# A change to a kernel

A Trainium2 kernel in Tile. Each change is traced through the code before it is run; then its result is given, and at the end why.

## The inputs

From the reference program:

~~~python
D_MODEL = 1024
BATCH = 1
SEQ = 512
DEPTH = 1
MEM_LEN = 256
EPS = 1e-6
GDN_HEADS = 4
GDN_DK = 128
GDN_DV = 128
GDN_CONV = 4
GDN_CHUNK = 64
QK_A = GDN_HEADS * GDN_DK
V_A = GDN_HEADS * GDN_DV
QKV_A = 2 * QK_A + V_A
CONV_CH = 512
CONV_K = 31
XA_HEADS = 4
XA_DH = 128
XA_W = XA_HEADS * XA_DH
N_BRANCH = 3
FFN_DIM = 2816
FFN_CONV = 3
IN_DIM = QKV_A + GDN_HEADS + GDN_HEADS + V_A + 2 * CONV_CH + XA_W + N_BRANCH * D_MODEL
kernel_name = "hybrid_gdn_conformer_xattn_block"
_drawn_inputs = setup_inputs
def setup_inputs(seed: int = 0) -> dict:
    key = jax.random.key(seed)
    ks = jax.random.split(key, 32)
    f32 = jnp.float32
    L = DEPTH
    def nrm(k, shape, fan_in):
        return jax.random.normal(k, shape, f32) * (fan_in ** -0.5)
    def gain(k, shape):
        return 1.0 + 0.02 * jax.random.normal(k, shape, f32)
    def bias(k, shape):
        return 0.02 * jax.random.normal(k, shape, f32)
    dt = jnp.exp(jax.random.uniform(ks[5], (L, GDN_HEADS), f32, math.log(1e-3), math.log(1e-1)))
    return {
        'x': jax.random.normal(ks[0], (BATCH, SEQ, D_MODEL), f32),
        'mem': jax.random.normal(ks[1], (BATCH, MEM_LEN, D_MODEL), f32),
        'norm_mix': gain(ks[2], (L, D_MODEL)),
        'w_in': nrm(ks[3], (L, D_MODEL, IN_DIM), D_MODEL),
        'gdn_conv_w': nrm(ks[4], (L, GDN_CONV, QKV_A), GDN_CONV),
        'gdn_dt_bias': dt + jnp.log(-jnp.expm1(-dt)),
        'gdn_a_log': jnp.log(jax.random.uniform(ks[6], (L, GDN_HEADS), f32, 1.0, 16.0)),
        'gdn_norm': gain(ks[7], (L, GDN_DV)),
        'w_gdn_out': nrm(ks[8], (L, V_A, D_MODEL), V_A),
        'cc_glu_b': bias(ks[9], (L, 2 * CONV_CH)),
        'cc_dw_w': nrm(ks[10], (L, CONV_K, CONV_CH), CONV_K),
        'cc_dw_b': bias(ks[11], (L, CONV_CH)),
        'cc_ln_w': gain(ks[12], (L, CONV_CH)),
        'cc_ln_b': bias(ks[13], (L, CONV_CH)),
        'w_cc_out': nrm(ks[14], (L, CONV_CH, D_MODEL), CONV_CH),
        'mem_norm': gain(ks[15], (L, D_MODEL)),
        'w_mem_kv': nrm(ks[16], (L, D_MODEL, 2 * XA_W), D_MODEL),
        'w_xa_out': nrm(ks[17], (L, XA_W, D_MODEL), XA_W),
        'gate_b': bias(ks[18], (L, N_BRANCH * D_MODEL)),
        'w_o': nrm(ks[19], (L, D_MODEL, D_MODEL), D_MODEL),
        'norm_ffn': gain(ks[20], (L, D_MODEL)),
        'w_up': nrm(ks[21], (L, D_MODEL, 2 * FFN_DIM), D_MODEL),
        'ffn_dw_w': nrm(ks[22], (L, FFN_CONV, FFN_DIM), FFN_CONV),
        'ffn_dw_b': bias(ks[23], (L, FFN_DIM)),
        'w_down': nrm(ks[24], (L, FFN_DIM, D_MODEL), FFN_DIM),
        'norm_final': gain(ks[25], (D_MODEL,)),
    }
def setup_inputs(seed=0):
    import zlib
    import numpy as np
    out = dict(_drawn_inputs(seed))
    spreads = {}
    factors = {'norm_mix': 4.114,
     'gdn_norm': 8.0,
     'cc_glu_b': 32.901,
     'cc_dw_b': 23.786,
     'cc_ln_w': 58.944,
     'cc_ln_b': 64.0,
     'mem_norm': 8.0,
     'gate_b': 8.0,
     'norm_ffn': 13.792,
     'ffn_dw_b': 19.186,
     'norm_final': 7.821}
    for name, (base, spread) in spreads.items():
        noise = np.random.default_rng([zlib.crc32(name.encode()), seed]).standard_normal(out[name].shape)
        drawn = base * np.exp(spread * noise) if base else spread * noise
        out[name] = __import__('jax').numpy.asarray(drawn.astype(out[name].dtype))
    for name, factor in factors.items():
        out[name] = (out[name] * factor).astype(out[name].dtype)
    return out
~~~

## The kernel

This version passes the check below.

~~~python
from collections import deque
from contextlib import ExitStack
import numpy as np
import concourse.bass as bass
import concourse.tile as tile
from concourse import mybir
from concourse._compat import with_exitstack
F32 = mybir.dt.float32
F32R = mybir.dt.float32r
AF = mybir.ActivationFunctionType
ALU = mybir.AluOpType
AX = mybir.AxisListType
P = 128
S = 512
LAG = 2
POOLC = (5, 6)
POOLX = ()
XQ = 4
WARM = 10
NSLOT = 72
D = 1024
KD = D // P
M = 256
H = 4
NT = S // P
F = 2816
NJ = F // P
EPS = 1e-6
SCALE = 128.0 ** -0.5
NEG = -1e30
_VEC = [("nmix", KD), ("nmem", KD), ("gconv", 12 * 4), ("gnorm", 1), ("glub", 8), ("dww", 4 * 31), ("dwb", 4),
        ("lnw", 4), ("lnb", 4), ("gateb", 24), ("nffn", KD), ("fdw", NJ * 3), ("fdb", NJ), ("nfin", KD),
        ("dt", H), ("alog", H), ("wab", KD * 8)]
VOFF, _o = {}, 0
for _n, _w in _VEC:
    VOFF[_n] = (_o, _w)
    _o += _w
NVEC = _o
_CM = [("ident", P), ("cum", P), ("suf", P), ("one", P), ("mid", P), ("neg", P), ("blk", P), ("par", 64), ("sel8", 8), ("sel4", 4), ("fold", 8)]
COFF, _o = {}, 0
for _n, _w in _CM:
    COFF[_n] = (_o, _w)
    _o += _w
NCM = _o
@with_exitstack
def hybrid_kernel(ctx: ExitStack, tc: tile.TileContext, xT, memT, wall, vecs, cms, yT):
    nc = tc.nc
    PS = bass.MemoryType.PSUM
    const = ctx.enter_context(tc.tile_pool(name="const", bufs=1))
    tp = ctx.enter_context(tc.tile_pool(name="tp", bufs=1))
    wraw = ctx.enter_context(tc.tile_pool(name="wraw", bufs=4))
    wsp = ctx.enter_context(tc.tile_pool(name="wsp", bufs=4))
    cp = ctx.enter_context(tc.tile_pool(name="cp", bufs=1))
    dp = ctx.enter_context(tc.tile_pool(name="dp", bufs=1, space=bass.MemoryType.DRAM))
    psm = ctx.enter_context(tc.tile_pool(name="psm", bufs=3, space=PS))
    psg = ctx.enter_context(tc.tile_pool(name="psg", bufs=4, space=PS))
    pss = ctx.enter_context(tc.tile_pool(name="pss", bufs=1, space=PS))
    ctx.enter_context(tc.manual_schedule(engines={mybir.EngineType.PE, mybir.EngineType.SP}))
    uid = [0]
    def nm(p):
        uid[0] += 1
        return f"{p}{uid[0]}"
    slots = deque(range(NSLOT))
    owner = {}
    low = [99]
    def T(shape=(P, S), dt=F32, n="t"):
        i = slots.popleft()
        low[0] = min(low[0], len(slots))
        t = tp.tile(list(shape), dt, name=nm(n), tag=f"slot{i}")
        owner[t.tensor.name] = i
        return t
    def free(*ts):
        for t in ts:
            slots.append(owner.pop(t.tensor.name))
    def C(shape, dt=F32, n="c"):
        return cp.tile(list(shape), dt, name=nm(n))
    def MM():
        return psm.tile([P, S], F32, name=nm("mm"), tag="mm")
    def G(shape=(P, S)):
        return psg.tile(list(shape), F32, name=nm("g"), tag="g")
    def SM(shape):
        return pss.tile(list(shape), F32, name=nm("sm"), tag="sm")
    V, A, G_, PE = nc.vector, nc.scalar, nc.gpsimd, nc.tensor
    def f(t):
        return t.bitcast(F32)
    def sl(t):
        return slice(t * P, (t + 1) * P)
    phases = {}
    def act(ph, out, in_, func, **kw):
        i = A.activation(out, in_, func, **kw)
        for j in phases.get(ph - 1, ()):
            tc.add_manual_dep(i.ins, j.ins.name,
                              mybir.DependencyInfo(mybir.DependencyClass.NoSync, mybir.DependencyReason.DATA),
                              reason="table phase")
        phases.setdefault(ph, []).append(i)
    def MNE(o, i, w):
        V.tensor_scalar(o, i, w, None, op0=ALU.mult)
    def split(src, hi, lo, scale=None, eng=V):
        if scale is None:
            A.copy(hi, src)
            eng.tensor_tensor(lo, src, f(hi), op=ALU.subtract)
        else:
            A.activation(hi, src, AF.Copy, scale=scale)
            V.scalar_tensor_tensor(lo, src, scale, f(hi), op0=ALU.mult, op1=ALU.subtract)
    def run(main, *bgs):
        cnt = [0.0] * len(bgs)
        for _ in main:
            for i, (g, period) in enumerate(bgs):
                cnt[i] += 1
                while cnt[i] >= period:
                    cnt[i] -= period
                    next(g, None)
    def drain(g):
        n = 0
        for _ in g:
            n += 1
        if n: print("drained", n)
    def chain(*gs):
        for g in gs:
            yield from g
    def rr(*gs):
        gs = list(gs)
        while gs:
            for g in list(gs):
                try:
                    next(g)
                    yield
                except StopIteration:
                    gs.remove(g)
    def pause(n):
        for _ in range(n):
            yield
    vec = const.tile([P, NVEC], F32, name="vec")
    cm = const.tile([P, NCM], F32, name="cm")
    mraw = [T((P, 2, M), n="mraw") for _ in range(4)]
    nc.sync.dma_start(vec[:, :2 * KD], vecs[:, :2 * KD])
    def vc(n, i=0, w=1):
        o = VOFF[n][0]
        return vec[:, o + i:o + i + w]
    def cmat(n):
        o, w = COFF[n]
        return cm[:, o:o + w]
    ident = cmat("ident")
    ones = const.tile([P, 1], F32, name="ones")
    V.memset(ones, 1.0)
    mhalf = const.tile([P, 16], F32, name="mhalf")
    G_.memset(mhalf, -0.5)
    warm = T(n="warm")
    V.memset(warm, 1.0)
    act(0, warm[:, :1], ones, AF.Exp)
    ps = G()
    for _ in range(WARM):
        PE.matmul(ps[:, :P], warm[:, P:2 * P], warm[:, :P], start=True, stop=True)
    free(warm)
    chunks = {}
    state = [0]
    AHEAD = 4
    pos = [4 * KD]
    def fetch(upto):
        while state[0] < min(upto, wall.shape[0]):
            c = state[0]
            raw = wraw.tile([P, 8 * P], F32, name=nm("raw"), tag="raw")
            n = 4 * P if c < 2 else 8 * P
            for o in range(0, 8 * P, n):
                nc.sync.dma_start(raw[:, o:o + n], wall[c][:, o:o + n])
            hi = wsp.tile([P, 8 * P], F32R, name=nm("whi"), tag="whi")
            lo = wsp.tile([P, 8 * P], F32R, name=nm("wlo"), tag="wlo")
            for o in range(0, 8 * P, n):
                c_ = slice(o, o + n)
                split(raw[:, c_], hi[:, c_], lo[:, c_], eng=G_ if c in POOLC else V)
            chunks[c] = (hi, lo)
            state[0] += 1
    def wtile(i, n=1):
        fetch(i // 8 + AHEAD)
        hi, lo = chunks[i // 8]
        o = (i % 8) * P
        return hi[:, o:o + n * P], lo[:, o:o + n * P]
    last = [None]
    def proj(ps, xh, xl, at=None):
        n = len(xh)
        for k in range(n):
            hi, lo = wtile(pos[0] if at is None else at + k)
            if at is None:
                pos[0] += 1
            PE.matmul(ps, hi, xh[k], start=(k == 0), stop=False)
            PE.matmul(ps, hi, xl[k], start=False, stop=False)
            last[0] = PE.matmul(ps, lo, xh[k], start=False, stop=(k == n - 1))
            yield
    def paced(ins):
        tc.add_manual_dep(ins.ins, last[0].ins.name,
                          mybir.DependencyInfo(mybir.DependencyClass.NoSync, mybir.DependencyReason.DATA),
                          reason="pace")
    def colsum(ps, sqs, ts):
        for t in ts:
            for i, s in enumerate(sqs):
                PE.matmul(ps[:, t:t + 1], s[:, sl(t)], ones, start=(i == 0), stop=(i == len(sqs) - 1))
    def invroot(dst, src, scale):
        n = dst.shape[1]
        t = C((P, n))
        V.tensor_scalar(t, src, float(scale), EPS, op0=ALU.mult, op1=ALU.add)
        G_.tensor_tensor(dst, t, mhalf[:, :n], op=ALU.pow)
    def bcast(ps, r, nt):
        for t in range(nt):
            PE.matmul(ps[:, sl(t)], r[:, t:t + 1].to_broadcast([P, P]), ident, start=True, stop=True)
    def rows(src, nt, nq, rt):
        hl = C((P, nt, 2 * nq), F32R)
        V.tensor_copy(hl[:, :, :nq], src)
        V.tensor_tensor(hl[:, :, nq:], src, f(hl[:, :, :nq]), op=ALU.subtract)
        yield from pause(1)
        ps = SM((P, S))
        for t in range(nt):
            PE.transpose(ps[:2 * nq, sl(t)], f(hl[:, t]), ident)
        A.copy(rt, ps[:2 * nq, :nt * P])
        yield
    def squares(tiles, add):
        acc = None
        for t in tiles:
            s = T(n="sq")
            A.activation(s, t, AF.Square)
            if acc is not None:
                add.tensor_tensor(s, s, acc, op=ALU.add)
                free(acc)
            acc = s
        return acc
    x = [T(n="x") for _ in range(KD)]
    mn = [T((P, 2, M), n="mn") for _ in range(4)]
    mh = [T((P, 2, M), F32R, n="mh") for _ in range(4)]
    ml = [T((P, 2, M), F32R, n="ml") for _ in range(4)]
    def load_mem(i):
        nc.sync.dma_start(mraw[i], memT[:, 2 * i:2 * i + 2])
        for k in range(2):
            MNE(mn[i][:, k], mraw[i][:, k], vc("nmem", 2 * i + k))
        split(mn[i], mh[i], ml[i])
    load_mem(0)
    fetch(1)
    load_mem(1)
    fetch(2)
    load_mem(2)
    load_mem(3)
    for k in range(KD):
        nc.sync.dma_start(x[k], xT[:, k])
        if k == XQ:
            fetch(3)
    nc.sync.dma_start(vec[:, 2 * KD:], vecs[:, 2 * KD:])
    nc.sync.dma_start(cm, cms)
    fetch(6)
    msq = squares([m.rearrange("p a b -> p (a b)") for m in mraw], G_)
    G_.tensor_tensor(msq[:, :M], msq[:, :M], msq[:, M:], op=ALU.add)
    free(*mraw)
    rm, rx = C((P, 2)), C((P, NT))
    rmb = T((P, M), n="rmb")
    hh, hl = [], []
    def memnorm():
        yield from pause(6)
        ps = SM((P, 2))
        colsum(ps, [msq], range(2))
        free(msq)
        invroot(rm, ps, 1.0 / D)
        yield from pause(5)
        ps = G((P, M))
        bcast(ps, rm, 2)
        V.tensor_copy(rmb, ps)
        yield
    def xnorm():
        xsq = [squares(x[:4], V), squares(x[4:], V)]
        yield from pause(11)
        ps = SM((P, NT))
        colsum(ps, xsq, range(NT))
        free(*xsq)
        invroot(rx, ps, 1.0 / D)
        yield from pause(2)
        ps = G()
        bcast(ps, rx, NT)
        for k in range(KD):
            t = T(n="h")
            V.scalar_tensor_tensor(t, x[k], vc("nmix", k), ps, op0=ALU.mult, op1=ALU.mult)
            a, b = T(dt=F32R, n="hh"), T(dt=F32R, n="hl")
            split(t, a, b, eng=G_ if k in POOLX else V)
            free(t, x[k])
            hh.append(a)
            hl.append(b)
        yield
    km = [(T((P, 2, M), F32R, n="kmh"), T((P, 2, M), F32R, n="kml")) for _ in range(2)]
    vm = [(T(dt=F32R, n="vmh"), T(dt=F32R, n="vml")) for _ in range(2)]
    def mem_kv():
        vps = [MM(), MM()]
        for k in range(KD):
            wh, wl = wtile(4 * k, 4)
            for m in range(2):
                a, b = mh[k // 2][:, k % 2, sl(m)], ml[k // 2][:, k % 2, sl(m)]
                PE.matmul(vps[m], a, wh, start=(k == 0), stop=False)
                PE.matmul(vps[m], a, wl, start=False, stop=False)
                PE.matmul(vps[m], b, wh, start=False, stop=(k == KD - 1))
                yield
        for m in range(2):
            t = T(n="vm")
            A.activation(t, vps[m], AF.Copy, scale=rm[:, m:m + 1])
            split(t, *vm[m], eng=G_)
            free(t)
        for h in range(H):
            ps = MM()
            yield from proj(ps[:, :M], [mh[k // 2][:, k % 2] for k in range(KD)],
                            [ml[k // 2][:, k % 2] for k in range(KD)])
            t = T((P, M), n="km")
            V.tensor_tensor(t, ps[:, :M], rmb, op=ALU.mult)
            split(t, *(a[:, h % 2] for a in km[h // 2]), eng=G_)
            free(t)
        free(rmb, *mn, *mh, *ml)
    wab = [T((P, 4, P), F32R, n="wab") for _ in range(2)]
    for i in range(2):
        wv = vc("wab", 32 * i, 32).rearrange("p (k c) -> p k c", c=8)
        G_.memset(f(wab[i]), 0.0)
        A.copy(wab[i][:, :, :8], wv)
        V.tensor_tensor(wab[i][:, :, 8:16], wv, f(wab[i][:, :, :8]), op=ALU.subtract)
    gm, gx = memnorm(), xnorm()
    next(gx)
    run(mem_kv(), (gm, 1), (gx, 1))
    drain(gx)
    def C16():
        return C((P, NT, H))
    beta = C16()
    edec = C((P, 3, NT, H))
    eg, ekd, egl = edec[:, 0], edec[:, 1], edec[:, 2]
    dec = [T((P, H, P), n="dec") for _ in range(NT)]
    grow = T((16, S), F32R, n="grow")
    sel8 = const.tile([16, 8], F32R, name="sel8")
    V.tensor_copy(sel8, cmat("sel8")[:16])
    sel4 = const.tile([8, 4], F32R, name="sel4")
    V.tensor_copy(sel4, cmat("sel4")[:8])
    ps_ab = MM()
    def rep(ap):
        return ap.unsqueeze(1).to_broadcast([P, NT, H])
    def proj_ab():
        for k in range(KD):
            w = wab[k // 4][:, k % 4]
            PE.matmul(ps_ab, w, hh[k], start=(k == 0), stop=False)
            PE.matmul(ps_ab, w, hl[k], start=False, stop=(k == KD - 1))
        free(*wab)
    def decay():
        abT = T((16, S), n="abT")
        V.tensor_copy(abT, ps_ab[:16])
        yield from pause(2)
        ps = SM((P, NT, 8))
        for t in range(NT):
            PE.matmul(ps[:, t], abT[:, sl(t)], cmat("fold")[:16], start=True, stop=True)
        free(abT)
        sa, sb, sc, sd = C16(), C16(), C16(), C16()
        ab = C((P, NT, 8))
        V.tensor_copy(ab, ps)
        ealog = C((P, H))
        act(0, ealog, vc("alog", 0, H), AF.Exp)
        V.tensor_tensor(sa, ab[:, :, :H], rep(vc("dt", 0, H)), op=ALU.add)
        V.scalar_tensor_tensor(sb, sa, -1.0, sa, op0=ALU.mult, op1=ALU.max)
        act(0, sb, sb, AF.Exp, scale=-1.0)
        V.tensor_scalar(sc, sb, 1.0, None, op0=ALU.add)
        V.scalar_tensor_tensor(sb, sc, -1.0, sb, op0=ALU.add, op1=ALU.subtract)
        V.reciprocal(sd, sc)
        V.tensor_tensor(sb, sb, sd, op=ALU.mult)
        act(0, sc, sc, AF.Ln)
        V.tensor_tensor(sc, sc, sb, op=ALU.subtract)
        V.scalar_tensor_tensor(sa, sa, 0.0, sc, op0=ALU.max, op1=ALU.add)
        V.scalar_tensor_tensor(sa, sa, -1.0, rep(ealog), op0=ALU.mult, op1=ALU.mult)
        act(0, beta, ab[:, :, H:], AF.Exp, scale=-1.0)
        V.tensor_scalar(beta, beta, 1.0, None, op0=ALU.add)
        V.reciprocal(beta, beta)
        yield from pause(8)
        ps = SM((P, 4, NT, H))
        for i, n in enumerate(("cum", "suf", "one", "mid")):
            PE.matmul(ps[:, i], cmat(n), sa, start=True, stop=True)
        act(0, edec, ps[:, :3], AF.Exp)
        mg = C((P, NT, 8))
        V.tensor_copy(mg[:, :, :H], ps[:, 3])
        V.tensor_copy(mg[:, :, H:], eg)
        yield from pause(3)
        yield from rows(mg, NT, 8, grow)
        yield from pause(2)
        for h in range(H):
            ps = G()
            PE.matmul(ps, sel8[:, h:h + 1].to_broadcast([16, P]), grow, start=True, stop=True)
            for t in range(NT):
                V.scalar_tensor_tensor(dec[t][:, h], ps[:, sl(t)], mg[:, t, h:h + 1], cmat("neg"),
                                       op0=ALU.subtract, op1=ALU.add)
            yield
        for t in range(NT):
            act(0, dec[t], dec[t], AF.Exp)
    qc = []
    def proj_qc():
        for h in range(H):
            ps = MM()
            yield from proj(ps, hh, hl)
            qh, ql = T(dt=F32R, n="qch"), T(dt=F32R, n="qcl")
            split(ps, qh, ql)
            qc.append((qh, ql))
    och, ocl = [None] * H, [None] * H
    pps = []
    def scores(hp):
        for t in range(NT):
            ps = G((P, 2, M))
            for i in range(2):
                qh, ql = qc[2 * hp + i]
                kh, kl = km[hp]
                PE.matmul(ps[:, i], qh[:, sl(t)], kh[:, i], start=True, stop=False)
                PE.matmul(ps[:, i], qh[:, sl(t)], kl[:, i], start=False, stop=False)
                PE.matmul(ps[:, i], ql[:, sl(t)], kh[:, i], start=False, stop=True)
            nmx = C((P, 2))
            V.tensor_reduce(nmx, ps, axis=AX.X, op=ALU.max)
            V.tensor_scalar(nmx, nmx, -SCALE, None, op0=ALU.mult)
            e, z = T((P, 2, M), n="e"), C((P, 2))
            for i in range(2):
                act(0, e[:, i], ps[:, i], AF.Exp, scale=SCALE, bias=nmx[:, i:i + 1], accum_out=z[:, i:i + 1])
            V.reciprocal(z, z)
            for i in range(2):
                V.tensor_scalar(e[:, i], e[:, i], z[:, i:i + 1], None, op0=ALU.mult)
            pps.append(e)
            yield
        free(*km[hp], *qc[2 * hp], *qc[2 * hp + 1])
    def mixmem(hp):
        for i in range(2):
            h = 2 * hp + i
            pT = [(T(dt=F32R, n="pTh"), T(dt=F32R, n="pTl")) for _ in range(2)]
            for m in range(2):
                ps = G()
                for t in range(NT):
                    PE.transpose(ps[:, sl(t)], pps[hp * NT + t][:, i, sl(m)], ident)
                split(ps, *pT[m])
                yield
            yield
            ps = G()
            for m in range(2):
                (vh, vl), (ph, pl) = vm[m], pT[m]
                PE.matmul(ps, vh[:, sl(h)], ph, start=(m == 0), stop=False)
                PE.matmul(ps, vh[:, sl(h)], pl, start=False, stop=False)
                PE.matmul(ps, vl[:, sl(h)], ph, start=False, stop=(m == 1))
            och[h], ocl[h] = T(dt=F32R, n="och"), T(dt=F32R, n="ocl")
            split(ps, och[h], ocl[h])
            for a in pT:
                free(*a)
            yield
        free(*pps[hp * NT:(hp + 1) * NT])
        if hp:
            for a in vm:
                free(*a)
    proj_ab()
    gd = decay()
    run(proj_qc(), (gd, 1))
    drain(gd)
    u, cc = [], []
    def proj_glu(part):
        for c in range(4):
            ps = MM()
            yield from proj(ps, hh, hl)
            t = T(n="u")
            if part == 0:
                A.activation(t, ps, AF.Identity, bias=vc("glub", c))
                u.append(t)
            else:
                act(1, t, ps, AF.Sigmoid, bias=vc("glub", 4 + c))
                V.tensor_tensor(u[c], u[c], t, op=ALU.mult)
                free(t)
    def conv31():
        for c in range(4):
            a = T(n="cc")
            cc.append(a)
            V.tensor_scalar(a, u[c], vc("dww", c * 31 + 30), vc("dwb", c), op0=ALU.mult, op1=ALU.add)
            yield
            for s in range(1, 31):
                paced(V.scalar_tensor_tensor(a[:, s:], u[c][:, :S - s], vc("dww", c * 31 + 30 - s), a[:, s:],
                                             op0=ALU.mult, op1=ALU.add))
                yield
            free(u[c])
    ga = chain(scores(0), scores(1), mixmem(0), mixmem(1))
    run(proj_glu(0), (ga, 1))
    drain(ga)
    run(proj_glu(1))
    def proj_conv(dst, c0):
        for c in range(c0, c0 + 4):
            ps = MM()
            yield from proj(ps, hh, hl)
            t = T(n="qkv")
            A.activation(t, ps, AF.Copy, scale=vc("gconv", c * 4 + 3))
            for s in range(1, 4):
                V.scalar_tensor_tensor(t[:, s:], ps[:, :S - s], vc("gconv", c * 4 + 3 - s), t[:, s:],
                                       op0=ALU.mult, op1=ALU.add)
            act(2, t, t, AF.Silu)
            dst.append(t)
    sz = []
    def proj_z():
        for h in range(H):
            ps = MM()
            yield from proj(ps, hh, hl)
            t = T(n="sz")
            act(2, t, ps, AF.Silu)
            sz.append(t)
    q, k_, v = [], [], []
    rq, rk = C16(), C16()
    kbc, kgc, kdc = C16(), C16(), C16()
    at = [T((P, H, P), n="at") for _ in range(NT)]
    qkm = []
    NB = P // 32
    d_in = dp.tile([NT * H * NB, 32 * P + 32], F32, name="d_in")
    d_out = dp.tile([NT * H * NB, 32, 2, 32], F32, name="d_out")
    tc32 = C((P, NT * H, 2, 32))
    def cb(c16, t):
        return c16[:, t].unsqueeze(2).to_broadcast([P, H, P])
    def l2(r, src):
        ps = SM((P, NT, H))
        for h in range(H):
            s = T(n="sq")
            A.activation(s, src[h], AF.Square)
            for t in range(NT):
                PE.matmul(ps[:, t, h:h + 1], s[:, sl(t)], ones, start=True, stop=True)
            free(s)
            yield
        invroot(r.rearrange("p t h -> p (t h)"), ps.rearrange("p t h -> p (t h)"), 1.0)
    def gdn_k():
        yield from l2(rk, k_)
        V.tensor_tensor(kbc, beta, rk, op=ALU.mult)
        V.tensor_tensor(kgc, kbc, eg, op=ALU.mult)
        V.tensor_tensor(kdc, ekd, rk, op=ALU.mult)
        yield from pause(6)
        krow = T((8, S), F32R, n="krow")
        yield from rows(kbc, NT, H, krow)
        yield from pause(2)
        kb = []
        for h in range(H):
            ps = G()
            PE.matmul(ps, sel4[:, h:h + 1].to_broadcast([8, P]), krow, start=True, stop=True)
            t = T(n="kb")
            V.tensor_tensor(t, k_[h], ps, op=ALU.mult)
            kb.append(t)
            yield
        free(krow)
        wr = d_in.rearrange("(t b) x -> t (b x)", t=NT * H)[:, :P * P].rearrange("t (p i) -> p t i", p=P)
        for t in range(NT):
            G_.tensor_tensor(dec[t], dec[t], cb(rk, t), op=ALU.mult)
            ps = G((P, H, P))
            for h in range(H):
                PE.matmul(ps[:, h], k_[h][:, sl(t)], kb[h][:, sl(t)], start=True, stop=True)
            V.tensor_tensor(at[t], ps, dec[t], op=ALU.mult)
            A.dma_start(wr[:, t * H:(t + 1) * H], at[t])
            yield
        free(*kb)
    def gdn_q():
        yield from l2(rq, q)
        for t in range(NT):
            ps = G((P, H, P))
            for h in range(H):
                PE.matmul(ps[:, h], k_[h][:, sl(t)], q[h][:, sl(t)], start=True, stop=True)
            o = T((P, H, P), n="qkm")
            V.tensor_tensor(o, ps, dec[t], op=ALU.mult)
            free(dec[t])
            qkm.append(o)
            yield
        for h in range(H):
            ps = G()
            PE.matmul(ps, sel8[:, H + h:H + h + 1].to_broadcast([16, P]), grow, start=True, stop=True)
            V.tensor_tensor(q[h], q[h], ps, op=ALU.mult)
            yield
        free(grow)
    def base_inverse():
        n = NT * H * NB
        blk = [T((n, 16, 32), n="blk") for _ in range(2)]
        ti = [T((n, 32, 16), n="ti") for _ in range(2)]
        rd = d_in[:, :32 * P].rearrange("q (j i) -> q j i", j=32)
        for a in range(2):
            A.dma_start(blk[a], rd[:, 16 * a:16 * a + 16, :32])
            G_.memset(ti[a], 0.0)
            G_.memset(ti[a].rearrange("p i c -> p (i c)")[:, 256 * a:256 * a + 256:17], 1.0)
        yield from pause(4)
        tmp = [T((n, S), n="tmp") for _ in range(2)]
        for j in range(31):
            for a, eng in enumerate((G_, V)):
                w, m = min(j + 1 - 16 * a, 16), 31 - j
                if w <= 0:
                    continue
                t = tmp[a][:, :m * w].rearrange("p (i c) -> p i c", c=w)
                eng.tensor_tensor(t, blk[j // 16][:, j % 16, j + 1:].unsqueeze(2).to_broadcast([n, m, w]),
                                  ti[a][:, j, :w].unsqueeze(1).to_broadcast([n, m, w]), op=ALU.mult)
                d = ti[a][:, j + 1:, :w]
                eng.tensor_tensor(d, d, t, op=ALU.subtract)
        free(*tmp, *blk)
        tit = [T((n, 16, 32), n="tit") for _ in range(2)]
        for a in (1, 0):
            V.tensor_copy(tit[a], ti[a].rearrange("p i c -> p c i"))
            A.dma_start(d_out[:, :, 0, 16 * a:16 * a + 16], ti[a])
            A.dma_start(d_out[:, 16 * a:16 * a + 16, 1], tit[a])
        free(*ti, *tit)
        A.dma_start(tc32.rearrange("p t a c -> p t (a c)"),
                    d_out.rearrange("(t b) i a c -> (b i) t (a c)", b=NB))
        yield
    tts, kds, kgs, vbs = [None] * NT, [None] * NT, [None] * NT, [None] * NT
    osq, oz = [], []
    st = [None]
    blkm = cmat("blk").rearrange("p (b c) -> p b c", c=32)
    parm = cmat("par").rearrange("p (b c) -> p b c", c=32)
    def invert(t):
        tc_ = tc32[:, t * H:(t + 1) * H]
        tm, tt_ = T((P, H, 64), n="tm"), T((P, H, P), n="tt")
        tts[t] = tt_
        G_.tensor_tensor(tm.rearrange("p h (b c) -> p h b c", c=32),
                         tc_[:, :, 0].unsqueeze(2).to_broadcast([P, H, 2, 32]),
                         parm.unsqueeze(1).to_broadcast([P, H, 2, 32]), op=ALU.mult)
        G_.tensor_tensor(tt_.rearrange("p h (b c) -> p h b c", c=32),
                         tc_[:, :, 1].unsqueeze(2).to_broadcast([P, H, NB, 32]),
                         blkm.unsqueeze(1).to_broadcast([P, H, NB, 32]), op=ALU.mult)
        lo = [slice(64 * p, 64 * p + 32) for p in range(2)]
        up = [slice(64 * p + 32, 64 * p + 64) for p in range(2)]
        ps = G((P, H, 32))
        for h in range(H):
            for a, b in zip(lo, up):
                PE.matmul(ps[b, h], at[t][a, h, b], tc_[a, h, 0], start=True, stop=True)
        m1 = T((P, H, 32), n="m1")
        for b in up:
            A.copy(m1[b], ps[b])
        yield
        px, py = G((P, H, 32)), G((P, H, 32))
        for h in range(H):
            for a, b in zip(lo, up):
                PE.matmul(px[b, h], tc_[b, h, 1], m1[b, h], start=True, stop=True)
                PE.matmul(py[a, h], m1[b, h], tc_[b, h, 1], start=True, stop=True)
        for a, b in zip(lo, up):
            V.tensor_scalar(tm[b, :, :32], px[b], -1.0, None, op0=ALU.mult)
            A.activation(tt_[a, :, b], py[a], AF.Copy, scale=-1.0)
        free(m1)
        yield
        a, b = slice(0, 64), slice(64, P)
        ps = G((P, H, 64))
        for h in range(H):
            PE.matmul(ps[b, h], at[t][a, h, b], tm[a, h], start=True, stop=True)
        m1 = T((P, H, 64), n="m1")
        A.copy(m1[b], ps[b])
        yield
        ps = G((P, H, 64))
        for h in range(H):
            PE.matmul(ps[a, h], m1[b, h], tt_[b, h, b], start=True, stop=True)
        V.tensor_scalar(tt_[a, :, b], ps[a], -1.0, None, op0=ALU.mult)
        free(tm, at[t], m1)
        yield
    def prep(t):
        ps = G((P, H, P))
        for h in range(H):
            PE.transpose(ps[:, h], k_[h][:, sl(t)], ident)
        if t < NT - 1:
            kds[t] = T((P, H, P), n="kd")
            V.tensor_tensor(kds[t], ps, cb(kdc, t), op=ALU.mult)
        if t:
            kgs[t] = T((P, H, P), n="kg")
            V.tensor_tensor(kgs[t], ps, cb(kgc, t), op=ALU.mult)
        yield
        ps = G((P, H, P))
        for h in range(H):
            PE.transpose(ps[:, h], v[h][:, sl(t)], ident)
        vbs[t] = T((P, H, P), n="vb")
        V.tensor_tensor(vbs[t], ps, cb(beta, t), op=ALU.mult)
        if t == NT - 1:
            free(*k_, *v)
        yield
    def scan(t):
        if t:
            ps = G((P, H, P))
            for h in range(H):
                PE.matmul(ps[:, h], kgs[t][:, h], tts[t][:, h], start=True, stop=True)
            nw = T((P, H, P), n="nw")
            A.activation(nw, ps, AF.Copy, scale=-1.0)
            free(kgs[t])
            yield
        ps = G((P, H, P))
        for h in range(H):
            PE.matmul(ps[:, h], tts[t][:, h], vbs[t][:, h], start=True, stop=(t == 0))
            if t:
                PE.matmul(ps[:, h], nw[:, h], st[0][:, h], start=False, stop=True)
        vn = T((P, H, P), n="vn")
        A.copy(vn, ps)
        free(tts[t], vbs[t])
        if t:
            free(nw)
        yield
        yield
        if t < NT - 1:
            ps = G((P, H, P))
            for h in range(H):
                PE.matmul(ps[:, h], kds[t][:, h], vn[:, h], start=True, stop=True)
            free(kds[t])
            sn = T((P, H, P), n="st")
            if t == 0:
                V.tensor_copy(sn, ps)
            else:
                for h in range(H):
                    V.scalar_tensor_tensor(sn[:, h], st[0][:, h], egl[:, t, h:h + 1], ps[:, h],
                                           op0=ALU.mult, op1=ALU.add)
            yield
        ps = G((P, H, P))
        for h in range(H):
            if t:
                PE.matmul(ps[:, h], st[0][:, h], q[h][:, sl(t)], start=True, stop=False)
            PE.matmul(ps[:, h], vn[:, h], qkm[t][:, h], start=(t == 0), stop=True)
        s = T((P, H, P), n="sq")
        A.activation(s, ps, AF.Square)
        osq.append(s)
        for h in range(H):
            if t == 0:
                oz.append(T(n="oz"))
            V.tensor_tensor(oz[h][:, sl(t)], ps[:, h], sz[h][:, sl(t)], op=ALU.mult)
        free(vn, qkm[t])
        if t:
            free(st[0])
        if t < NT - 1:
            st[0] = sn
        else:
            free(*q, *sz)
        yield
    oah, oal = [], []
    def out_norm():
        ps = SM((P, NT, H))
        for t in range(NT):
            for h in range(H):
                PE.matmul(ps[:, t, h:h + 1], osq[t][:, h], ones, start=True, stop=True)
            free(osq[t])
            if t % 2 == 0:
                yield
        rqs, ro = C16(), C16()
        V.tensor_scalar(rqs, rq, SCALE, None, op0=ALU.mult)
        V.tensor_tensor(ro, ps, rqs, op=ALU.mult)
        V.tensor_tensor(ro, ro, rqs, op=ALU.mult)
        rof = ro.rearrange("p t h -> p (t h)")
        invroot(rof, rof, 1.0 / P)
        V.tensor_tensor(ro, ro, rqs, op=ALU.mult)
        yield from pause(5)
        orow = T((8, S), F32R, n="orow")
        yield from rows(ro, NT, H, orow)
        yield from pause(2)
        for h in range(H):
            ps = G()
            PE.matmul(ps, sel4[:, h:h + 1].to_broadcast([8, P]), orow, start=True, stop=True)
            V.scalar_tensor_tensor(oz[h], oz[h], vc("gnorm"), ps, op0=ALU.mult, op1=ALU.mult)
            a, b = T(dt=F32R, n="oah"), T(dt=F32R, n="oal")
            split(oz[h], a, b)
            free(oz[h])
            oah.append(a)
            oal.append(b)
            yield
        free(orow)
    gc = conv31()
    run(proj_conv(k_, 4), (gc, 3))
    gk = gdn_k()
    run(proj_conv(q, 0), (gk, 1.3), (gc, 4))
    gq = chain(gk, base_inverse(), gdn_q())
    run(proj_conv(v, 8), (gq, 1), (gc, 4))
    gp = chain(gq, prep(0), prep(1))
    run(proj_z(), (chain(pause(8), gp), 2), (gc, 1.5))
    gi = chain(gp, pause(8), rr(invert(0), invert(1)), rr(invert(2), invert(3), chain(scan(0), prep(2), prep(3))),
               scan(1), pause(1), scan(2), pause(1), scan(3), pause(1), out_norm())
    mg_ = [None] * KD
    def branch(br, yh, yl, add):
        sgs = []
        for o in range(KD + LAG):
            if o < KD:
                ps = MM()
                yield from proj(ps, hh, hl)
                sg = T(n="sg")
                act(3, sg, ps, AF.Sigmoid, bias=vc("gateb", br * KD + o))
                sgs.append(sg)
            o -= LAG
            if o >= 0:
                if not yh:
                    raise RuntimeError("branch input")
                sg = sgs[o]
                ps = MM()
                yield from proj(ps, yh, yl)
                V.tensor_tensor(sg, sg, ps, op=ALU.mult)
                if mg_[o] is None:
                    mg_[o] = sg
                else:
                    add.tensor_tensor(mg_[o], mg_[o], sg, op=ALU.add)
                    free(sg)
        free(*yh, *yl)
    run(branch(2, och, ocl, G_), (gi, 1.6), (gc, 1.3))
    uh, ul = [], []
    def addup(ts):
        s = T(n="s")
        V.tensor_tensor(s, ts[0], ts[1], op=ALU.add)
        for t in ts[2:]:
            V.tensor_tensor(s, s, t, op=ALU.add)
        return s
    def lnorm():
        s = addup(cc)
        yield from pause(6)
        ps = SM((P, NT))
        colsum(ps, [s], range(NT))
        free(s)
        mu = C((P, NT))
        V.tensor_scalar(mu, ps, 1.0 / 512, None, op0=ALU.mult)
        yield from pause(2)
        ps = G()
        bcast(ps, mu, NT)
        for c in range(4):
            V.tensor_tensor(cc[c], cc[c], ps, op=ALU.subtract)
        s = squares(cc, V)
        yield from pause(10)
        ps = SM((P, NT))
        colsum(ps, [s], range(NT))
        free(s)
        rl = C((P, NT))
        invroot(rl, ps, 1.0 / 512)
        yield from pause(4)
        ps = G()
        bcast(ps, rl, NT)
        for c in range(4):
            V.tensor_tensor(cc[c], cc[c], ps, op=ALU.mult)
            sg = T(n="sg")
            act(3, sg, cc[c], AF.Sigmoid, scale=vc("lnw", c), bias=vc("lnb", c))
            A.activation(cc[c], cc[c], AF.Identity, scale=vc("lnw", c), bias=vc("lnb", c))
            V.tensor_tensor(cc[c], cc[c], sg, op=ALU.mult)
            a, b = T(dt=F32R, n="uh"), T(dt=F32R, n="ul")
            split(cc[c], a, b)
            free(cc[c], sg)
            uh.append(a)
            ul.append(b)
        yield
    gl = chain(gc, pause(30), lnorm())
    run(branch(0, oah, oal, G_), (gi, 1), (gl, 1))
    run(branch(1, uh, ul, V), (gl, 1))
    drain(gl)
    free(*hh, *hl)
    mgh, mgl = [], []
    for o in range(KD):
        a, b = T(dt=F32R, n="mgh"), T(dt=F32R, n="mgl")
        split(mg_[o], a, b)
        free(mg_[o])
        mgh.append(a)
        mgl.append(b)
    fh, fl, x1 = [], [], []
    fsq = [None]
    def proj_o():
        for o in range(KD):
            t = T(n="x1")
            nc.sync.dma_start(t, xT[:, o])
            ps = MM()
            yield from proj(ps, mgh, mgl)
            V.tensor_tensor(t, t, ps, op=ALU.add)
            x1.append(t)
            a, b = T(dt=F32R, n="fh"), T(dt=F32R, n="fl")
            split(t, a, b, vc("nffn", o))
            fh.append(a)
            fl.append(b)
            s = T(n="sq")
            A.activation(s, t, AF.Square)
            if o == 0:
                fsq[0] = s
            else:
                V.tensor_tensor(fsq[0], fsq[0], s, op=ALU.add)
                free(s)
    run(proj_o())
    free(*mgh, *mgl)
    rf = C((P, NT))
    rfb = T(n="rfb")
    def fnorm():
        yield from pause(5)
        ps = SM((P, NT))
        colsum(ps, fsq, range(NT))
        free(*fsq)
        invroot(rf, ps, 1.0 / D)
        yield from pause(5)
        ps = G()
        bcast(ps, rf, NT)
        V.tensor_copy(rfb, ps)
        yield
    ah, al = [], []
    def ffn_up():
        for j in range(NJ):
            ps = MM()
            yield from proj(ps, fh, fl)
            pv = G()
            gv = proj(pv, fh, fl)
            for _ in range(8 if j == 0 else 1):
                next(gv)
                yield
            g = T(n="fg")
            V.tensor_tensor(g, ps, rfb, op=ALU.mult)
            c = T(n="fc")
            A.activation(c, g, AF.Identity, scale=vc("fdw", 3 * j + 2), bias=vc("fdb", j))
            for s in (1, 2):
                V.scalar_tensor_tensor(c[:, s:], g[:, :S - s], vc("fdw", 3 * j + 2 - s), c[:, s:],
                                       op0=ALU.mult, op1=ALU.add)
            act(4, c, c, AF.Silu)
            free(g)
            G_.tensor_tensor(c, c, rfb, op=ALU.mult)
            yield from gv
            V.tensor_tensor(c, c, pv, op=ALU.mult)
            if j == NJ - 1:
                free(*fh, *fl)
            a, b = T(dt=F32R, n="ah"), T(dt=F32R, n="al")
            split(c, a, b)
            free(c)
            ah.append(a)
            al.append(b)
    gf = fnorm()
    run(ffn_up(), (gf, 1))
    nsq = [None, None]
    HS = S // 2
    def ffn_down():
        for o in range(KD - 1):
            ps = MM()
            yield from proj(ps, ah, al)
            V.tensor_tensor(x1[o], x1[o], ps, op=ALU.add)
            s = T(n="sq")
            A.activation(s, x1[o], AF.Square)
            if o == 0:
                nsq[0] = s
            else:
                V.tensor_tensor(nsq[0], nsq[0], s, op=ALU.add)
                free(s)
            A.activation(x1[o], x1[o], AF.Copy, scale=vc("nfin", o))
    rn = C((P, NT))
    def final_norm(t0, t1):
        c, n = slice(t0 * P, t1 * P), t1 - t0
        ps = SM((P, NT))
        colsum(ps, nsq, range(t0, t1))
        invroot(rn[:, t0:t1], ps[:, t0:t1], 1.0 / D)
        yield from pause(4)
        ps = G((P, n * P))
        bcast(ps, rn[:, t0:t1], n)
        w = 4 // n
        for o in range(0, KD, w):
            y = T((P, w, n * P), n="y")
            for k in range(w):
                if o + k == KD - 1:
                    V.scalar_tensor_tensor(y[:, k], x1[o + k][:, c], vc("nfin", o + k), ps, op0=ALU.mult, op1=ALU.mult)
                else:
                    V.tensor_tensor(y[:, k], x1[o + k][:, c], ps, op=ALU.mult)
            (nc.sync if o // w % 2 else A).dma_start(yT[o:o + w, :, c].rearrange("o p c -> p o c"), y)
        yield
    nsq[1] = T(n="sq")
    def last_tile(t0, t1):
        c, n = slice(t0 * P, t1 * P), (t1 - t0) * P
        ps = MM()
        yield from proj(ps[:, :n], [t[:, c] for t in ah], [t[:, c] for t in al], at=pos[0])
        V.tensor_tensor(x1[KD - 1][:, c], x1[KD - 1][:, c], ps[:, :n], op=ALU.add)
        A.activation(nsq[1][:, c], x1[KD - 1][:, c], AF.Square)
    run(ffn_down())
    run(last_tile(0, 2))
    run(last_tile(2, 4), (chain(pause(4), final_norm(0, 2)), 1))
    drain(final_norm(2, 4))
    print('low', low)
def _tiles(w):
    k, n = w.shape
    return w.reshape(k // P, P, n // P, P).transpose(2, 0, 1, 3).reshape(-1, P, P)
def _cols(v):
    return np.asarray(v).reshape(-1, P).T
def _layout(i):
    g = {n: np.asarray(a) for n, a in i.items()}
    w = g["w_in"][0]
    ab, z, glu, qc, gate = 1536, 1544, 2056, 3080, 3592
    kv = g["w_mem_kv"][0]
    parts = [kv[:, 512:].reshape(KD, P, 4, P).transpose(0, 2, 1, 3).reshape(-1, P, P), _tiles(kv[:, :512])]
    parts += [_tiles(w[:, qc:qc + 512]), _tiles(w[:, glu:glu + 1024]), _tiles(w[:, 512:1024]),
              _tiles(w[:, :512]), _tiles(w[:, 1024:1536])]
    def mixed(br, wo):
        a = _tiles(w[:, gate + br * D:gate + (br + 1) * D]).reshape(KD, 8, P, P)
        b = _tiles(wo).reshape(KD, 4, P, P)
        seq = []
        for o in range(KD + LAG):
            seq += ([a[o]] if o < KD else []) + ([b[o - LAG]] if o >= LAG else [])
        return np.concatenate(seq)
    parts.append(_tiles(w[:, z:z + 512]))
    parts.append(mixed(2, g["w_xa_out"][0]))
    parts.append(mixed(0, g["w_gdn_out"][0]))
    parts.append(mixed(1, g["w_cc_out"][0]))
    parts.append(_tiles(g["w_o"][0]))
    up = g["w_up"][0]
    a = np.stack([_tiles(up[:, :F]).reshape(NJ, 8, P, P), _tiles(up[:, F:]).reshape(NJ, 8, P, P)], 1)
    parts.append(a.reshape(-1, P, P))
    parts.append(_tiles(g["w_down"][0]))
    wall = np.concatenate(parts)
    wall = wall.reshape(-1, 8, P, P).transpose(0, 2, 1, 3).reshape(-1, P, 8 * P)
    cw = g["gdn_conv_w"][0]
    dw = g["cc_dw_w"][0]
    fw = g["ffn_dw_w"][0]
    def taps(c):
        k, n = c.shape
        return c.reshape(k, n // P, P).transpose(2, 1, 0).reshape(P, -1)
    vec = {"nmix": _cols(g["norm_mix"][0]), "nmem": _cols(g["mem_norm"][0]), "gconv": taps(cw),
           "gnorm": _cols(g["gdn_norm"][0]), "glub": _cols(g["cc_glu_b"][0]), "dww": taps(dw),
           "dwb": _cols(g["cc_dw_b"][0]), "lnw": _cols(g["cc_ln_w"][0]), "lnb": _cols(g["cc_ln_b"][0]),
           "gateb": _cols(g["gate_b"][0]), "nffn": _cols(g["norm_ffn"][0]), "fdw": taps(fw),
           "fdb": _cols(g["ffn_dw_b"][0]), "nfin": _cols(g["norm_final"]),
           "dt": np.broadcast_to(g["gdn_dt_bias"][0], (P, H)), "alog": np.broadcast_to(g["gdn_a_log"][0], (P, H)),
           "wab": w[:, ab:ab + 8].reshape(KD, P, 8).transpose(1, 0, 2).reshape(P, -1)}
    vecs = np.concatenate([vec[n] for n, _ in _VEC], 1)
    r = np.arange(P)
    row, col = r[:, None], r[None, :]
    def sel(n):
        return (row % n == np.arange(n)[None, :]).astype(np.float32)
    c = {"ident": np.eye(P), "cum": row <= col, "suf": row > col, "one": np.ones((P, P)),
         "mid": ((row >= 64) & (row <= col)).astype(np.float32) - ((row < 64) & (row > col)),
         "neg": np.where(col >= row, 0.0, NEG), "blk": row // 32 == col // 32,
         "par": row // 32 % 2 == np.arange(64)[None, :] // 32, "sel8": sel(8), "sel4": sel(4), "fold": sel(8)}
    cms = np.concatenate([np.asarray(c[n], np.float32) for n, _ in _CM], 1)
    xT = g["x"][0].T.reshape(KD, P, S).transpose(1, 0, 2)
    memT = g["mem"][0].T.reshape(KD, P, M).transpose(1, 0, 2)
    return {"xT": xT, "memT": memT, "wall": wall, "vecs": vecs, "cms": cms}
_INS = ["xT", "memT", "wall", "vecs", "cms"]
def kernel(**inputs):
    import concourse.bacc as _bacc
    from concourse.bass_utils import run_bass_kernel_spmd as _run
    nc = _bacc.Bacc("TRN2", target_bir_lowering=False, num_devices=1)
    lay = _layout(inputs)
    arrays, args = {}, []
    for name in _INS:
        a = np.ascontiguousarray(lay[name])
        arrays[name] = a
        args.append(nc.dram_tensor(name, a.shape, mybir.dt.from_np(a.dtype), kind="ExternalInput").ap())
    args.append(nc.dram_tensor("yT", (KD, P, S), F32, kind="ExternalOutput").ap())
    with tile.TileContext(nc, schedule_with_timeline_sim=True) as tc:
        hybrid_kernel(tc, *args)
    r = _run(nc, [arrays], core_ids=[0])
    y = r.results[0]["yT"]
    return np.ascontiguousarray(y.reshape(D, S).T).reshape(1, S, D)
~~~

## The check

Each version is built for the chip and then run in the instruction-level simulator with its race detector on. The run must end, and the outputs must be finite and agree with the reference within bounds. A version can fail by a data race, a semaphore race, a deadlock, NaN or inf, wrong values, a read of memory that it has not written, or a refusal by the build. The simulator fills memory that was never written with NaN and refuses most reads of bytes that still belong to an earlier tile. Tile gives a tile its slot at its first write; tiles of one tag take their slots in the order in which the code first writes them, while other ready work may be reordered; a deadlock over slots is found when the kernel is built.

## Change 1, to the kernel above

~~~diff
--- before.py
+++ after.py
@@ -14,8 +14,13 @@
 S = 512
 LAG = 2
 POOLC = (5, 6)
-POOLX = ()
-XQ = 4
+POOLX = (2, 5)
+XQ = 3
+XV = 4
+KA = 1
+PM = 6
+PX = 11
+PX2 = 2
 WARM = 10
 NSLOT = 72
 D = 1024
@@ -237,13 +242,18 @@
     fetch(2)
     load_mem(2)
     load_mem(3)
+    fetch(XV)
+    xh = [T(dt=F32R, n="xh") for _ in range(KD)]
+    xl = [T(dt=F32R, n="xl") for _ in range(KD)]
     for k in range(KD):
         nc.sync.dma_start(x[k], xT[:, k])
+        split(x[k], xh[k], xl[k], vc("nmix", k))
         if k == XQ:
-            fetch(3)
+            fetch(5)
+    nc.sync.dma_start(cm[:, :P], cms[:, :P])
+    fetch(6)
     nc.sync.dma_start(vec[:, 2 * KD:], vecs[:, 2 * KD:])
-    nc.sync.dma_start(cm, cms)
-    fetch(6)
+    nc.sync.dma_start(cm[:, P:], cms[:, P:])
     msq = squares([m.rearrange("p a b -> p (a b)") for m in mraw], G_)
     G_.tensor_tensor(msq[:, :M], msq[:, :M], msq[:, M:], op=ALU.add)
     free(*mraw)
@@ -251,7 +261,7 @@
     rmb = T((P, M), n="rmb")
     hh, hl = [], []
     def memnorm():
-        yield from pause(6)
+        yield from pause(PM)
         ps = SM((P, 2))
         colsum(ps, [msq], range(2))
         free(msq)
@@ -261,29 +271,33 @@
         bcast(ps, rm, 2)
         V.tensor_copy(rmb, ps)
         yield
+    rxb = T(n="rxb")
     def xnorm():
-        xsq = [squares(x[:4], V), squares(x[4:], V)]
-        yield from pause(11)
+        xsq = squares(x, V)
+        yield from pause(PX)
         ps = SM((P, NT))
-        colsum(ps, xsq, range(NT))
-        free(*xsq)
+        colsum(ps, [xsq], range(NT))
+        free(xsq)
         invroot(rx, ps, 1.0 / D)
-        yield from pause(2)
+        yield from pause(PX2)
         ps = G()
         bcast(ps, rx, NT)
+        V.tensor_copy(rxb, ps)
+        yield
         for k in range(KD):
             t = T(n="h")
-            V.scalar_tensor_tensor(t, x[k], vc("nmix", k), ps, op0=ALU.mult, op1=ALU.mult)
+            V.scalar_tensor_tensor(t, x[k], vc("nmix", k), rxb, op0=ALU.mult, op1=ALU.mult)
             a, b = T(dt=F32R, n="hh"), T(dt=F32R, n="hl")
             split(t, a, b, eng=G_ if k in POOLX else V)
             free(t, x[k])
             hh.append(a)
             hl.append(b)
-        yield
+            yield
     km = [(T((P, 2, M), F32R, n="kmh"), T((P, 2, M), F32R, n="kml")) for _ in range(2)]
     vm = [(T(dt=F32R, n="vmh"), T(dt=F32R, n="vml")) for _ in range(2)]
-    def mem_kv():
+    def mem_v():
         vps = [MM(), MM()]
+        pos[0] = 4 * KD
         for k in range(KD):
             wh, wl = wtile(4 * k, 4)
             for m in range(2):
@@ -297,7 +311,10 @@
             A.activation(t, vps[m], AF.Copy, scale=rm[:, m:m + 1])
             split(t, *vm[m], eng=G_)
             free(t)
-        for h in range(H):
+    def mem_k():
+        for h in range(H):
+            if h == KA:
+                proj_ab()
             ps = MM()
             yield from proj(ps[:, :M], [mh[k // 2][:, k % 2] for k in range(KD)],
                             [ml[k // 2][:, k % 2] for k in range(KD)])
@@ -312,10 +329,6 @@
         G_.memset(f(wab[i]), 0.0)
         A.copy(wab[i][:, :, :8], wv)
         V.tensor_tensor(wab[i][:, :, 8:16], wv, f(wab[i][:, :, :8]), op=ALU.subtract)
-    gm, gx = memnorm(), xnorm()
-    next(gx)
-    run(mem_kv(), (gm, 1), (gx, 1))
-    drain(gx)
     def C16():
         return C((P, NT, H))
     beta = C16()
@@ -383,14 +396,6 @@
             yield
         for t in range(NT):
             act(0, dec[t], dec[t], AF.Exp)
-    qc = []
-    def proj_qc():
-        for h in range(H):
-            ps = MM()
-            yield from proj(ps, hh, hl)
-            qh, ql = T(dt=F32R, n="qch"), T(dt=F32R, n="qcl")
-            split(ps, qh, ql)
-            qc.append((qh, ql))
     och, ocl = [None] * H, [None] * H
     pps = []
     def scores(hp):
@@ -440,10 +445,26 @@
         if hp:
             for a in vm:
                 free(*a)
-    proj_ab()
+    qc = []
+    def proj_qc():
+        for h in range(H):
+            ps = MM()
+            yield from proj(ps, xh, xl)
+            t = T(n="qc")
+            V.tensor_tensor(t, ps, rxb, op=ALU.mult)
+            qh, ql = T(dt=F32R, n="qch"), T(dt=F32R, n="qcl")
+            split(t, qh, ql, eng=G_)
+            free(t)
+            qc.append((qh, ql))
+        free(*xh, *xl)
+    gm, gx = memnorm(), xnorm()
+    next(gx)
+    run(mem_v(), (gm, 1), (gx, 1))
+    run(proj_qc(), (gx, 1))
+    drain(gx)
+    free(rxb)
     gd = decay()
-    run(proj_qc(), (gd, 1))
-    drain(gd)
+    run(mem_k(), (gd, 1))
     u, cc = [], []
     def proj_glu(part):
         for c in range(4):
@@ -468,7 +489,7 @@
                                              op0=ALU.mult, op1=ALU.add))
                 yield
             free(u[c])
-    ga = chain(scores(0), scores(1), mixmem(0), mixmem(1))
+    ga = chain(gd, scores(0), scores(1), mixmem(0), mixmem(1))
     run(proj_glu(0), (ga, 1))
     drain(ga)
     run(proj_glu(1))
@@ -952,8 +973,8 @@
     w = g["w_in"][0]
     ab, z, glu, qc, gate = 1536, 1544, 2056, 3080, 3592
     kv = g["w_mem_kv"][0]
-    parts = [kv[:, 512:].reshape(KD, P, 4, P).transpose(0, 2, 1, 3).reshape(-1, P, P), _tiles(kv[:, :512])]
-    parts += [_tiles(w[:, qc:qc + 512]), _tiles(w[:, glu:glu + 1024]), _tiles(w[:, 512:1024]),
+    parts = [kv[:, 512:].reshape(KD, P, 4, P).transpose(0, 2, 1, 3).reshape(-1, P, P)]
+    parts += [_tiles(w[:, qc:qc + 512]), _tiles(kv[:, :512]), _tiles(w[:, glu:glu + 1024]), _tiles(w[:, 512:1024]),
               _tiles(w[:, :512]), _tiles(w[:, 1024:1536])]
     def mixed(br, wo):
         a = _tiles(w[:, gate + br * D:gate + (br + 1) * D]).reshape(KD, 8, P, P)
~~~

### Trace

1. Hunks in order.
 - Constants: `POOLX = (2, 5)`, `XQ = 3`, and new `XV`, `KA = 1`, `PM`, `PX`, `PX2`.
 - Load hunk: `fetch(XV)`, sixteen slots `xh`/`xl`, a scaled `split` of each `x[k]`, `fetch(5)` after k=3, and `cm` loaded as two column ranges.
 - `memnorm`: the pause becomes `PM`.
 - `xnorm`: one `squares(x, V)`, a new `rxb` copy of the broadcast, and a yield per k.
 - `mem_kv` is divided into `mem_v`, which sets `pos[0] = 4 * KD`, and `mem_k`, which calls `proj_ab()` when `h == KA`.
 - The old `run(mem_kv()...)` block is removed.
 - `proj_qc` moves, reads `xh`/`xl`, multiplies by `rxb`, and frees `xh`/`xl`.
 - The direct `proj_ab()` before `decay` is removed. The new order is mem_v, proj_qc, drain gx, then `run(mem_k(), (gd, 1))`.
 - `ga` now begins with `gd`.
 - `_layout`: the qc weights come before the k weights.

2. Load hunk: who writes the scalar that `split(x[k], xh[k], xl[k], vc("nmix", k))` reads? `nmix` occupies vec columns 0 to 7, and `vec[:, :2 * KD]` is the first DMA, so it is written. `A.activation(hi, src, AF.Copy, scale=scale)` writes the F32R tile, and `V.scalar_tensor_tensor` forms the low part from SBUF operands. `cm[:, :P]` is `ident`, and `cm[:, P:]` is the rest; together they cover `cm`. `ident` precedes `bcast` in the text, and `cum`/`fold`/`neg` precede `decay`. This closes.

3. Weight buffers: `wsp` has four slots per tag. `fetch(4)` fills chunks 0 to 3; `fetch(5)` and `fetch(6)` add chunks 4 and 5, whose `hi`/`lo` wait for the last PE readers of chunks 0 and 1. Those readers are in `mem_v`, whose operands are `mh`, `ml` and chunks 0 to 3, so they do not need chunk 4. The raw slot of chunk 4 waits only for chunk 0's split, so the SP queue moves on to `vec` and `cm`. No cycle appears.

4. Weight order: v holds 32 tiles (0 to 31), qc 32 to 63, k 64 to 95, glu from 96. `mem_v` sets `pos[0] = 32` and indexes 4k. `proj_qc` advances 32 to 64, and `mem_k` 64 to 96. `_layout` lists kv[:, 512:], qc, kv[:, :512], glu. They match.

5. Is there space in `NSLOT = 72`? At the `proj_qc` peak: mn, mh, ml 12; xh, xl 16; rmb 1; rxb 1; km 4; vm 4; wab 2; dec 4; grow 1. That is 45. hh, hl add 16 for 61, with x gone. qch, qcl add 8 for 69; the `t` of h=3 makes 70. Each x freed earlier offsets one of the hh/hl pair, so earlier totals are lower: with the ninth tile `xsq` and x[8] alive, the count is 45 + 8 + 1 plus a temporary. `popleft` never meets an empty deque.

6. Is `rxb` written before `proj_qc` reads it? `next(gx)` takes pause yield 1. `mem_v` yields 16 times. Yields 2 to 11 end the pause of 11, two more end `PX2`, and the next call does `bcast` and `V.tensor_copy(rxb, ps)`. That is the thirteenth of the 16, so the write is in the text before `V.tensor_tensor(t, ps, rxb, ...)`. The remaining three calls handle k = 0 to 2 (0, 1, 2), and the others run in the first `proj_qc` head. `drain(gx)` leaves all eight `hh`. `free(rxb)` follows.

7. `rm` and `rmb`: memnorm takes 6 pauses, then colsum and 5 pauses, then the broadcast on its twelfth call, within the 16 of `mem_v`. The `A.activation(t, vps[m], ..., scale=rm[...])` comes after the loop, and `mem_k` reads `rmb` later still. `split(..., eng=G_)` reads SBUF tiles only, so the Trainium skill's rule that GpSimd cannot touch PSUM (PSUM page) is kept.

8. Now `run(mem_k(), (gd, 1))`. Who writes `ps_ab` before `decay` reads it? The only writer is `proj_ab`:
 `PE.matmul(ps_ab, w, hh[k], start=(k == 0), stop=False)`.
 Its only call is now in `mem_k`, under `if h == KA:` with `KA = 1`.
 The reader is the first statement pair of `decay`: `abT = T((16, S), n="abT")` and `V.tensor_copy(abT, ps_ab[:16])`, before its first yield.

9. First trips by hand.
 - `gd = decay()` only makes the generator. `run` pulls `mem_k` once: h=0, not KA; `ps = MM()`; `proj` at k=0 emits three matmuls and yields.
 - `cnt[0]` becomes 1, which meets `period` 1, so `next(gd)` runs: `abT` is taken and `V.tensor_copy(abT, ps_ab[:16])` is issued.
 - At this point no instruction has written `ps_ab`; `MM()` only declared it.
 - Trip 2 (h=0, k=1): `gd` goes through the second pause yield.
 - Trip 3: `gd` issues the four `fold` matmuls on `abT`, frees it, and emits the softplus and the `beta` chain.
 - Trip 8 ends h=0's k=7. Only on the ninth pull does `h == 1` call `proj_ab()`, eight `gd` steps after the read.

10. Could something reorder the read after the write? Tile draws dependencies from the traced access order, so the later `proj_ab` matmul is a write after a read, and it is held behind the copy rather than the reverse. Could an earlier copy of `proj_ab` survive? The diff deletes `-    proj_ab()` and adds it only in `mem_k`, so no.

11. What would the copy see? `ps_ab` has no first write, so it has no data of its own. The "mm" banks were last used by `vps`, the `proj_qc` outputs and the h=0 k output, so whatever bank it names is another tile's or unwritten. The values feed `sa`, `beta` and `edec`, so they are not dead. The simulator refuses most reads of bytes of an earlier tile. Whether the builder itself stops first on a tile read before its first write is not shown by the printed lines.

12. Remaining places. `ga = chain(gd, scores(0), ...)`: `gd` needs about 20 calls, fewer than the 32 yields of `mem_k`, so the chain only carries what is left. The scores read `km` after `mem_k` ends. `free(*wab)` happens once. `free(*xh, *xl)` follows their last matmul in the text. No further fault.

13. Weighing: the read of `ps_ab` in `decay` eight trips before `proj_ab` writes it follows from generator order alone, so it holds on every schedule. Everything else closed. The forecast is a failure by a read of memory that this tile has never had written; a refusal or slot deadlock in the build is the less likely form.

Verdict before the run: it reads memory that it has not written, or goes out of bounds (chance of passing: 4 in 100).

### Result

The version read memory that it had not written, or went out of bounds.

~~~text
RuntimeError: Attempt to read data for psum tensor mm86_276 (id: 2) accessed memory that's potentially conflicting with
  - mm146_510 (line 83, id: 11)
~~~

## Trying a fix

Steps 8 and 9 found it. Counting `nm` calls, `mm86` is `ps_ab` and `mm146` the `proj_qc` output of h=2, a user of one of the three "mm" banks. A repair must start `decay` after `proj_ab`: with `KA = 1`, eight trips later.

~~~diff
--- before.py
+++ after.py
@@ -464,5 +464,5 @@
     drain(gx)
     free(rxb)
-    gd = decay()
+    gd = chain(pause(KA * KD), decay())
     run(mem_k(), (gd, 1))
     u, cc = [], []
~~~

Calls 1 to 8 of `gd` are spent in the pause while h=0 of `mem_k` runs. The ninth pull issues `proj_ab()` first, and only then does call 9 copy `ps_ab`. The remaining 24 calls cover the 22 that `decay` needs, and `ga` begins with `gd` in any case. Slot use falls after `proj_qc`, whose peak is 70 of 72. What stays open is a second fault in the new load order, hidden by the first; none is seen. Chance of passing: 88 in 100.

The patched version passed the check.

The run confirms that `decay` must start after `proj_ab()`; it was not run on a chip. The patch cures the fault: the copy now has `ps_ab`'s matmuls before it in traced order. It spends the first eight calls of `gd` beside h=0 in `mem_k`, calls in which `decay` had no valid input. `KA` set to 0 would also put the write first, but would give up the place after the first key head.

## Why change 1 failed

The rule is the check's own: the simulator refuses most reads of bytes that still belong to an earlier tile, and a tile has its slot only from its first write. The order in which the code issues a write and a read is all that Tile can preserve. In the passing kernel `proj_ab()` stood before `gd = decay()`, so the copy always had a writer ahead of it.

A chip would be harmed by the code's order: `beta` and the decays would come from another tile's values.

The trace in hindsight. Steps 8 and 9 decided it: right cause. Five false details.

Step 3: "`fetch(4)` fills chunks 0 to 3"; `fetch(1)` and `fetch(2)` had filled 0 and 1, so it adds 2 and 3.

Step 5: "the count is 45 + 8 + 1 plus a temporary"; `msq` is still held while `squares(x, V)` runs, since `memnorm` frees it only at its seventh call, so the count there is 56, still below 72. The step also names an `x[8]`, which does not exist: `x` holds eight tiles, `x[0]` to `x[7]`.

Step 9: "eight `gd` steps after the read"; the read is in the first of eight `gd` calls, so seven follow it.

Step 11: "last used by `vps`"; four `proj_qc` outputs and the h=0 key output come after `vps` in a pool of three, so `vps` is no bank's last user.

Step 11 left open whether the build would stop first; the message reports a read refused over another tile's bytes. Step 12's finding of no further fault agrees with the pass of the patched version.

To carry over. When a producer call is moved inside one generator while its consumer runs as a background generator beside it, count the consumer's steps to its first read against the trip in which the producer is called.
